# A change to a kernel

A Trainium2 kernel in raw Bass. Each change is traced through the code before it is run; then its result is given, and at the end why.

## The inputs

From the reference program:

~~~python
D_MODEL = 1024
BATCH = 1
SEQ = 256
DEPTH = 2
CTX_LEN = 256
GRID_W = 64
EPS = 1e-6
BR_WIDTH = D_MODEL // 2
N_BRANCH = 3
DA_SUB = 64
DA_VDIM = 2 * DA_SUB
DA_HEADS = BR_WIDTH // DA_VDIM
DA_QK = DA_HEADS * 2 * DA_SUB
BLOCK_Q = 128
ROPE_BASE = 10000.0
ROPE_NF = DA_SUB // 4
HY_WIDTH = BR_WIDTH
HY_SHORT = 3
HY_BANDS = 16
HY_EMB = 1 + 2 * HY_BANDS
HY_HIDDEN = 64
HY_TARGET = 1e-2
HY_FAST_DECAY = 0.3
HY_SLOW_DECAY = 1.5
HY_MIN_DECAY = math.log(HY_TARGET) / HY_SLOW_DECAY
HY_MAX_DECAY = math.log(HY_TARGET) / HY_FAST_DECAY
GM_WIDTH = BR_WIDTH
GM_GROUPS = 8
GM_CHUNK = 128
COL_K = 0
COL_V = COL_K + DA_QK
COL_Q = COL_V + BR_WIDTH
COL_GA = COL_Q + DA_QK
COL_HY = COL_GA + BR_WIDTH
COL_GB = COL_HY + 3 * HY_WIDTH
COL_GM = COL_GB + BR_WIDTH
COL_GC = COL_GM + 2 * GM_WIDTH
COL_MG = COL_GC + BR_WIDTH
COL_END = COL_MG + N_BRANCH * D_MODEL
N_HEADS = 16
HEAD_DIM = 64
ATTN_DIM = N_HEADS * HEAD_DIM
ROT_DIM = HEAD_DIM // 4
ROPE_THETA = 500000.0
D_FF = 2816
def setup_inputs(seed=0):
    out = dict(first_inputs(seed))
    for name, value in second_inputs(seed + 1).items():
        if name != "x":
            out[name + "_2"] = value
    return out
def setup_inputs(seed=0):
    import zlib
    import numpy as np
    out = dict(_drawn_inputs(seed))
    spreads = {}
    factors = {'da_lambda': 5.81,
     'da_subln': 4.72,
     'hy_short_b': 3.471,
     'gm_ln_g': 8.0,
     'gm_ln_b': 8.0,
     'gm_bs': 2.708,
     'ffn1_norm_2': 5.003,
     'mix_norm_2': 7.568,
     'ffn2_norm_2': 5.536,
     'kv_norm_2': 8.0,
     'final_norm_2': 2.722}
    for name, (base, spread) in spreads.items():
        noise = np.random.default_rng([zlib.crc32(name.encode()), seed]).standard_normal(out[name].shape)
        drawn = base * np.exp(spread * noise) if base else spread * noise
        out[name] = __import__('jax').numpy.asarray(drawn.astype(out[name].dtype))
    for name, factor in factors.items():
        out[name] = (out[name] * factor).astype(out[name].dtype)
    return out
~~~

## The kernel

This version passes the check below. Parts that the changes do not touch are left out, as marked.

~~~python
import math
from contextlib import ExitStack
import concourse.bass as bass
import numpy as np
from concourse import mybir
F32 = mybir.dt.float32
F32R = mybir.dt.float32r
ALU = mybir.AluOpType
ACT = mybir.ActivationFunctionType
AX_X = mybir.AxisListType.X
P = 128
T = 256
TT = T // P
D = 1024
KD = D // P
BR = 512
KB = BR // P
DEPTH = 2
FF = 2816
FPAIRS = FF // (2 * P)
HEADS_A, SUB = 4, 64
HEADS_B, HD = 16, 64
SLOT = 1024
RING = 3
SEG = 3 * P
EPS = 1e-6
TWO_PI_HI = 6.28125
TWO_PI_LO = 2 * math.pi - 6.28125
ROUND = 1.5 * 2 ** 23
PI_SAFE = 3.1415925
# ... lines 31 to 34 left out
MERGE_TURN = 3 * (3 + 2)
MERGE_AT = PASS_SLOTS - MERGE_SLOTS - dict(PASS)["wo"]
ADA_SLOTS = 3 * D // P
ADA_TURN = 6
ADA_TURNS = ADA_SLOTS // ADA_TURN
FFN_SLOTS = 3 * FF // P
SCORES, TURN, HEADS_OUT, MISC = 2, 4, 5, 7
COLUMNS = [("cond", 16), ("ada_sum", 2)]
# ... lines 43 to 51 stand in the diff
FILTER_CONSTS = [("dft_sin_k", TT * T), ("dft_nyq", TT * P), ("decay", TT * BR), ("filter_z", T)]
LAYER = [("ln_g", BR), ("ln_b", BR), ("mix_bias", KB * P), ("mix_w", 8 * P)]
FILTER = [("w1", 64), ("w2", 64), ("w3", 2 * BR)]
def places(parts):
    out, at = {}, 0
    for name, n in parts:
        out[name] = (at, at + n)
        at += n
    return out, at
def build(nc, weights, x_in, ctx_in, cols_in, consts_in, filter_consts_in, layer_in, filter_in, lam_in, out):
    col_at, ncols = places(COLUMNS)
# ... lines 63 to 65 left out
    filter_at, nfilter = places(FILTER)
# ... lines 67 to 69 left out
    def stretch(name, dram, n):
        nonlocal stream_len
        start[name] = stream_len
# ... lines 73 to 79 stand in the diff
    stretch("pass1_wo", dram_pass[0] + MERGE_AT + MERGE_SLOTS, 8)
    stretch("ctx_k", dram_pass[1], 4)
    stretch("ctx_v", dram_pass[1] + 8, 4)
    stretch("pass2", dram_pass[1], PASS_SLOTS)
# ... lines 84 to 89 left out
    for name, n in tail:
        stretch(name, dram, n)
# ... lines 92 to 99 left out
    with ctx:
        def sb(name, shape, dt=F32):
            return ctx.enter_context(nc.sbuf_tensor(name, shape, dt))
        def sem(name):
            return ctx.enter_context(nc.semaphore(name))
        PS = ctx.enter_context(nc.psum_tensor("PS", [P, 8, 512], F32))
        raw = sb("raw", [P, RING, SLOT])
# ... lines 107 to 109 left out
        cx = sb("cx", [P, KD, T])
# ... lines 111 to 118 left out
        cols = sb("cols", [P, ncols])
        consts = sb("consts", [P, nconsts])
# ... lines 121 to 125 left out
        zeros = sb("zeros", [P, P], mybir.dt.bfloat16)
        eps = sb("eps", [P, 1])
        c_parts = sb("c_parts", [P, KD, 4], F32R)
        c_act = sb("c_act", [P, 16])
# ... lines 130 to 135 left out
        def col(name, j=0, n=1):
            a = col_at[name][0] + j
            return cols[:, a:a + n]
# ... lines 139 to 144 left out
        def scratch(a, n, **kw):
            return arena[:, a:a + n]
# ... lines 147 to 158 left out
        probs = scratch(2048, 1024).rearrange("p (m n) -> p m n", m=2)
        mixw = scratch(3072, 512)
        mixw_t = scratch(3584, 2048).rearrange("p (b k t) -> p b k t", b=2, k=4)
        head_y = scratch(5632, 1024).rearrange("p (h q d) -> p h q d", h=4, q=2)
        y = scratch(6656, 1024).rearrange("p (k t) -> p k t", k=KB)
        squared = scratch(6656, 1024).rearrange("p (n d) -> p n d", n=8)
        hy = scratch(7680, 3072).rearrange("p (k t) -> p k t", k=12)
        u = hy[:, 4:8, :]
        gu = scratch(0, 1024).rearrange("p (k t) -> p k t", k=KB)
        gv = scratch(1024, 1024).rearrange("p (t c) -> p t c", t=TT)
        gvc = scratch(2048, 1024).rearrange("p (t c) -> p t c", t=TT)
        lnv = scratch(3584, 1024).rearrange("p (t c) -> p t c", t=TT)
        gate_act = scratch(4608, 1024).rearrange("p (b n) -> p b n", b=2)
        gated = scratch(5632, 512)
        u_tok = v[:, 0:2, :]
        prod = k[:, 0:4, :].rearrange("p (a k) t -> p a (k t)", a=2)
        yspec = q[:, :, :].rearrange("p (a k) t -> p a (k t)", a=4)
        hw = q[:, :, :].rearrange("p (d t a) c -> p d t (a c)", d=2, t=TT)
# ... lines 177 to 192 stand in the diff
        act_lo = g_lo[:, 0:4, :].rearrange("p (b f) t -> p b f t", b=2)
# ... lines 194 to 202 stand in the diff
        neg_max = stat[:, 0:8]
        mx = stat[:, 8:16]
        den = stat[:, 16:24]
# ... lines 206 to 215 left out
        lam = stat[:, 76:77]
        wden = stat[:, 80:82]
        signal = stat[:, 82:83]
# ... lines 219 to 224 stand in the diff
        w_used = sem("w_used")
        consts_loaded = sem("consts_loaded")
        x_loaded = sem("x_loaded")
        ctx_loaded = sem("ctx_loaded")
        layer_loaded = sem("layer_loaded")
        filter_loaded = sem("filter_loaded")
# ... lines 231 to 237 left out
        ada_rows_ready = sem("ada_rows_ready")
        ada_turned = sem("ada_turned")
        ada_taken = sem("ada_taken")
        fil_mm = sem("fil_mm")
        fil_arg = sem("fil_arg")
        fil_sin = sem("fil_sin")
# ... lines 244 to 310 left out
        def at(value, i, per):
            return value if i is None else i * per + value
# ... lines 313 to 318 left out
        def sources(p):
            return cx if ON_CTX[p] else x
# ... lines 321 to 334 left out
            return sq_behind if nid_lo == 0 else normed
        def squares_of(nid):
# ... lines 337 to 342 stand in the diff
                    src = weights[bass.ds(i * dper + d, 1)].rearrange("o p n -> (o p) n")
                    sp.wait_ge(w_lo_ready, i * per + (n - RING + 1))
                else:
# ... lines 346 to 351 stand in the diff
                    dm, da = dram_pass[0] + MERGE_AT, dram_pass[1] - ADA_SLOTS
                    with sp.Fori(0, 4) as i:
                        for b in range(3):
                            for j in range(2):
                                load(n0 + 5 * b + j, da + 2 * b + j, i, 15, ADA_TURN)
# ... lines 357 to 359 left out
                first = RING if n0 == 0 else 0
                for j in range(first):
                    load(n0 + j, d0 + j)
                turns_ = (count - first) // RING
                if turns_ > 1:
                    with sp.Fori(0, turns_) as i:
                        for j in range(RING):
                            load(n0 + first + j, d0 + first + j, i)
                    first += turns_ * RING
                for j in range(first, count):
                    load(n0 + j, d0 + j)
# ... lines 371 to 386 stand in the diff
            pool.dma_start(layer[:, :], layer_in[1]).then_inc(layer_loaded, 16)
            pool.wait_ge(out_ready, KD)
# ... lines 389 to 391 left out
        def _(pe):
            def mm3(dst, hi, lo, m_hi_, m_lo_, first, last, **kw):
                pe.matmul(dst, hi, m_hi_, start=first, stop=False, **kw)
                pe.matmul(dst, hi, m_lo_, start=False, stop=False, **kw)
                return pe.matmul(dst, lo, m_hi_, start=False, stop=last, **kw)
            def slot_ready(c, i, per):
                pe.wait_ge(w_lo_ready, at(c + 1, i, per))
            def project(c, dst, i=None, per=0, tiles=None, hi=h_hi, lo=h_lo, nk=KD):
                slot_ready(c, i, per)
                r = c % RING
                for kk in range(nk):
                    if tiles is not None:
# ... lines 404 to 407 left out
                mm.then_inc(w_used, 1)
# ... lines 409 to 411 left out
            def token_pair(c, bank, hi=h_hi, lo=h_lo):
# ... lines 413 to 422 left out
                mm.then_inc(w_used, 2)
            def norm(nid):
                bank = NORM_BANK(nid)
                for c in range(4):
                    pe.wait_ge(sq_ready, 4 * MS_ORDER.index(nid) + c + 1)
                    for kk in (2 * c, 2 * c + 1):
                        mm = pe.matmul(PS[:, bank, 0:T], ones[:, :], squares_of(nid)[:, kk, :], start=(kk == 0),
# ... lines 430 to 433 left out
            def ada(c, turn, m, banks, i=None):
                per = 0 if i is None else MERGE_TURN
                if m == 1 and turn > 0:
                    pe.wait_ge(ada_taken, at(turn, i, 1))
                if m == 2:
                    pe.wait_ge(ada_rows_ready, at(3 * turn + 1, i, 3))
                dst = PS[0:4, banks[m % 2], 0:T]
                for half in range(2):
                    slot_ready(c + half, i, per)
                    r = (c + half) % RING
                    for j in range(4):
                        kk, w = 4 * half + j, slice(j * T, (j + 1) * T)
                        pe.matmul(dst, c_parts[:, kk, :], w_hi[:, r, w], start=(kk == 0), stop=False)
# ... lines 447 to 476 stand in the diff
                for n, (d, t) in enumerate([(0, 0), (0, 1), (1, 0), (1, 1)]):
                    mm = pe.matmul(PS[:, 2, :], ones[:, :], h_sq[:, d, t, :], start=(n == 0), stop=(n == 3))
                mm.then_inc(fil_mm, 1)
            def filter_spectrum(l):
                pe.wait_ge(fil_h, l + 1)
                dft_c = const("dft_cos").rearrange("p (t f) -> p t f", t=TT)
                dft_s = fconst("dft_sin_k").rearrange("p (t f) -> p t f", t=TT)
                dft_n = fconst("dft_nyq").rearrange("p (t f) -> p t f", t=TT)
# ... lines 485 to 494 left out
                mm.then_inc(fil_mm, 1)
# ... lines 496 to 513 left out
            def turn(p, n):
# ... lines 515 to 546 left out
            def run_pass(p):
# ... lines 548 to 620 left out
                each, per, ahead = (5, MERGE_TURN, 2) if p == 1 else (3, 9, 0)
                with pe.Fori(0, 4) as i:
                    for b in range(3):
# ... lines 624 to 634 left out
                        mm.then_inc(w_used, 1)
# ... lines 636 to 650 left out
            def down(c, s, f, i, per, last):
# ... lines 652 to 657 left out
                mm.then_inc(w_used, 1)
            def ffn(n, nid_lo):
# ... lines 660 to 663 left out
                def gate_up(c, s, i, base, tiles=None):
                    pe.wait_ge(gu_free, base if i is None else i * 2 + base)
                    pair(c, 2 * s, i, 12, tiles)
                    pair(c + 2, 2 * s + 1, i, 12)
                def downs(c, s, i, base, last=False):
                    pe.wait_ge(act_ready, base if i is None else i * 2 + base)
                    for f in range(2):
                        down(c + f, s, f, i, 12, last)
                g, a_ = 13 * n, FPAIRS * n
# ... lines 673 to 683 left out
            def scores2(n, unit):
                if unit >= 2:
                    pe.wait_ge(biased_ready, 8 * n + unit - 1)
                for h in range(2):
                    s = slice(HD * h, HD * h + HD)
                    bank = SCORES - 2 * (unit % 2) + h
# ... lines 690 to 740 left out
                        pe.wait_ge(src_ready, 4 * event + j - 1)
                    pair(c0 + 2 * j, 4 + j % 2, hi=g_hi, lo=g_lo,
                         tiles=(lambda kk: (o2_ready, 8 * n + kk + 1)) if j == 0 else None)
# ... lines 744 to 750 stand in the diff
            filter_hidden(1)
            ada_turn(1, 1)
            modulation(2)
            filter_taps(0)
            ada_turn(2, 1)
            modulation(3)
# ... lines 757 to 761 left out
            filter_taps(1)
# ... lines 763 to 811 left out
        def _(act):
            chain = [0]
            def link(ins):
                chain[0] += 1
                ins.then_inc(act_chain, 1)
                act.wait_ge(act_chain, chain[0])
            def split(c, i=None, per=0):
                if i is None and c >= TOTAL:
                    return
                r = c % RING
                if i is None:
                    act.wait_ge(raw_loaded[r], 16 * (c // RING + 1))
                    if c >= RING:
                        act.wait_ge(w_used, c - RING + 1)
                else:
                    act.wait_ge(raw_loaded[r], i * (16 * per // RING) + 16 * (c // RING + 1))
                    act.wait_ge(w_used, i * per + (c - RING + 1))
                nc.scalar.activation(w_hi[:, r, :], raw[:, r, :], ACT.Copy).then_inc(w_hi_ready, 1)
            def splits(c, n=2):
                for j in range(n):
                    split(c + j + RING)
            def squares(nid, src, event=None):
                for c in range(4):
                    if event is None:
                        act.wait_ge(ctx_loaded if src is cx else x_loaded, 16)
                    else:
                        act.wait_ge(src_ready, 4 * event + c + 1)
                    nc.scalar.activation(squares_of(nid)[:, 2 * c:2 * c + 2, :], src[:, 2 * c:2 * c + 2, :],
                                         ACT.Square).then_inc(sq_ready, 1)
# ... lines 841 to 843 left out
            def norm(nid, src, event=None):
                squares(nid, src, event)
                root(nid)
            def high(nid_lo, shift=None, hi=h_hi):
                for kk in range(KD):
                    act.wait_ge(norm_v, KD * nid_lo + kk + 1)
                    if shift is None:
                        ins = nc.scalar.activation(hi[:, kk, :], normed_of(nid_lo)[:, kk, :], ACT.Copy)
                    else:
# ... lines 853 to 866 stand in the diff
                    act.wait_ge(lam_dots, l + 1)
                    nc.scalar.activation(dot_exp, dots, ACT.Exp).then_inc(lam_exp, 1)
            def exps(p, n):
                nk = P * len(key_tiles(p))
                act.wait_ge(nm_ready, 8 * p + n + 1)
                for m in range(2):
                    ins = nc.scalar.activation(probs[:, m, 0:nk], PS[:, SCORES + m, 0:nk], ACT.Exp,
                                               bias=neg_max[:, m:m + 1], scale=SUB ** -0.5,
                                               accum_out=den[:, m:m + 1])
                ins.then_inc(p_ready, 1)
            def head_squares(p, n):
# ... lines 878 to 881 left out
                if n == 7:
                    link(ins)
            def taps(p, j):
                l = LAYER_OF[p]
                act.wait_ge(w_used, start[f"pass{p}"] + part["hy"] + 2 * j + 2)
# ... lines 887 to 908 left out
            def run_pass(p):
# ... lines 910 to 922 left out
                for j in range(2):
                    act.wait_ge(w_used, c0 + part["gu"] + 2 * j + 2)
                    nc.scalar.activation(gu[:, 2 * j:2 * j + 2, :], PS[:, j, :], ACT.Gelu).then_inc(act_evac, 1)
                for j in range(2):
                    act.wait_ge(w_used, c0 + part["gv"] + 2 * j + 2)
# ... lines 928 to 930 left out
                def gates(name, b):
                    for j in range(2):
                        c = c0 + part[name] + 2 * j
                        act.wait_ge(w_used, c + 2)
# ... lines 935 to 948 left out
                each, per, ahead = (5, MERGE_TURN, 2) if p == 1 else (3, 9, 0)
                with act.Fori(0, 4) as i:
                    for b in range(3):
# ... lines 952 to 955 left out
                        act.wait_ge(w_used, i * per + (c + 3))
# ... lines 957 to 959 left out
                act.wait_ge(w_used, start[f"pass{p}_wo"])
# ... lines 961 to 963 left out
            def ffn(n):
                c0 = start[f"ffn{n}"]
                def post(c, s, i, base, sbase):
                    for j in range(3):
                        split(c + j + RING, i, 12)
                    act.wait_ge(gu_free, base if i is None else i * 2 + base)
                    act.wait_ge(w_used, c + 4 if i is None else i * 12 + (c + 4))
# ... lines 971 to 1008 left out
                    take_turned2(n, unit)
                    heads_high(n, unit)
# ... lines 1011 to 1028 stand in the diff
            high(0, lambda kk: mod[:, 0, kk, 1:2])
            keys_queries(0)
            run_pass(0)
            squares(2, x)
# ... lines 1033 to 1035 left out
            act.wait_ge(w_used, start["pass1"])
# ... lines 1037 to 1039 left out
            squares(4, cx, 1)
# ... lines 1041 to 1044 left out
            squares(3, branch_out, OUT_EVENT[1])
# ... lines 1046 to 1081 left out
        def _(dve):
            V = nc.vector
            chain = [0]
            def link(ins):
                chain[0] += 1
                ins.then_inc(dve_chain, 1)
                dve.wait_ge(dve_chain, chain[0])
            def split(c, i=None, per=0):
                if i is None and c >= TOTAL:
                    return
                r = c % RING
                dve.wait_ge(w_hi_ready, c + 1 if i is None else i * per + (c + 1))
                V.tensor_tensor(w_lo[:, r, :], raw[:, r, :], f32(w_hi[:, r, :]), ALU.subtract).then_inc(w_lo_ready, 1)
            def splits(c, n=2):
                for j in range(n):
                    split(c + j + RING)
# ... lines 1098 to 1100 left out
            def norm_split(nid, nid_lo, src, g, shift=None, hi=h_hi, lo=h_lo):
# ... lines 1102 to 1105 left out
                def low(kk):
                    dve.wait_ge(norm_hi, KD * nid_lo + kk + 1)
                    if shift is None:
                        ins = V.tensor_tensor(lo[:, kk, :], normed_of(nid_lo)[:, kk, :], f32(hi[:, kk, :]), ALU.subtract)
                    else:
                        ins = V.scalar_tensor_tensor(lo[:, kk, :], normed_of(nid_lo)[:, kk, :], shift(kk), f32(hi[:, kk, :]),
                                                     ALU.add, ALU.subtract)
# ... lines 1113 to 1119 left out
            def post_norm(p, nid):
# ... lines 1121 to 1123 left out
                for kk in range(KD):
                    ins = V.scalar_tensor_tensor(branch_out[:, kk, :], branch_out[:, kk, :], gate[:, l, kk, w:w + 1], rstd,
                                                 ALU.mult, ALU.mult)
                link(ins)
                for c in range(4):
# ... lines 1129 to 1148 stand in the diff
                for w in range(2):
                    ins = V.tensor_tensor(mod[:, l, :, w], m[:, :, w], col(f"ada_b{l}", 0, 24), ALU.add)
                link(ins)
                for w in range(2):
                    V.scalar_tensor_tensor(gain[:, l, :, w], mod[:, l, KD:2 * KD, w], 1.0, col(f"norm_pre{l}", 0, KD),
                                           ALU.add, ALU.mult)
                    ins = V.tensor_tensor(gate[:, l, :, w], mod[:, l, 2 * KD:3 * KD, w], col(f"norm_post{l}", 0, KD),
# ... lines 1156 to 1178 stand in the diff
                    link(V.tensor_tensor(lam, dot_exp[:, 0:1], dot_exp[:, 1:2], ALU.subtract))
# ... lines 1180 to 1186 stand in the diff
                link(ins)
                link(V.memset(hw[0:1, 1, 0, :], 0.0))
                V.tensor_tensor(h_sum, hw[:, 0, :, :], hw[:, 1, :, :], ALU.add)
                V.tensor_tensor(h_dif, hw[:, 0, :, :], hw[:, 1, :, :], ALU.subtract).then_inc(fil_h, 1)
# ... lines 1191 to 1197 stand in the diff
                V.tensor_tensor(spec_ny[:, l, :], PS[:, 3, :], conv_rs, ALU.mult).then_inc(fil_taken, 1)
            def rope_turn(n, dst, cos, sin):
                def two(t):
# ... lines 1201 to 1204 left out
                link(V.tensor_tensor(rope_b.rearrange("p (k t) -> p k t", k=2),
                                     PS[:, MISC, :].rearrange("p (k t) -> p k t", k=2), two(sin), ALU.mult))
                V.tensor_tensor(dst, rope_a.rearrange("p (k t) -> p k t", k=2), rope_b.rearrange("p (k t) -> p k t", k=2),
                                ALU.add).then_inc(rope_out, 1)
            def take_values(c, bank, dst, done):
                dve.wait_ge(w_used, c + 2)
                V.tensor_copy(dst, PS[:, bank, :].rearrange("p (t c) -> p t c", t=TT)).then_inc(done, 1)
            def softmax_max(p, n):
                nk = P * len(key_tiles(p))
                dve.wait_ge(sc_done, 8 * p + n + 1)
                link(V.reduce_max(mx[:, 0:2], PS[:, SCORES:SCORES + 2, 0:nk], AX_X))
                V.tensor_scalar(neg_max[:, 0:2], mx[:, 0:2], -(SUB ** -0.5), None, ALU.mult).then_inc(nm_ready, 1)
            def softmax_mix(p, n):
# ... lines 1218 to 1222 left out
                V.scalar_tensor_tensor(mixw[:, 0:nk], probs[:, 1, 0:nk], wden[:, 0:1], mixw[:, 0:nk], ALU.mult,
                                       ALU.add).then_inc(mixw_ready, 1)
            def short_conv(p, j):
                l = LAYER_OF[p]
                dve.wait_ge(tap_ready, 6 * p + j + 1)
                def outer(tap, out_tokens, in_tokens):
                    for a_ in range(2):
                        f = 2 * j + a_
                        z = PS[:, j % 2, a_ * T:(a_ + 1) * T]
                        ins = V.scalar_tensor_tensor(hy[:, f, out_tokens], z[:, in_tokens], col(f"short_w{l}", 12 * tap + f),
# ... lines 1233 to 1235 left out
                outer(2, slice(0, T - 1), slice(1, T)).then_inc(dve_evac, 1)
# ... lines 1237 to 1247 left out
            def keys_queries(p, behind_second=None):
# ... lines 1249 to 1253 left out
                for j in range(4):
# ... lines 1255 to 1262 left out
                    else:
                        dve.wait_ge(w_used, c + 2)
# ... lines 1265 to 1271 left out
            def run_pass(p):
# ... lines 1273 to 1303 left out
                for t in range(TT):
                    ins = V.scalar_tensor_tensor(gvc[:, t, :], ln_sum[:, t:t + 1].to_broadcast([P, BR]), -1.0 / BR, gv[:, t, :],
# ... lines 1306 to 1316 left out
                V.tensor_tensor(yi, yi, prod, ALU.add).then_inc(yspec_ready, 1)
# ... lines 1318 to 1321 left out
                for t in range(TT):
                    ins = V.scalar_tensor_tensor(gvc[:, t, :], gvc[:, t, :], ln_rs[:, t:t + 1], row("ln_g"), ALU.mult,
                                                 ALU.mult)
                link(ins)
                for t in range(TT):
                    ins = V.tensor_tensor(lnv[:, t, :], gvc[:, t, :], row("ln_b"), ALU.add)
                ins.then_inc(lnv_ready, 1)
                dve.wait_ge(conv_done, p + 1)
                for c in range(KB):
                    ins = V.scalar_tensor_tensor(y[:, c, :], u[:, c, :], col(f"conv_bias{l}", c),
# ... lines 1332 to 1343 left out
                each, per, ahead = (5, MERGE_TURN, 2) if p == 1 else (3, 9, 0)
                with dve.Fori(0, 4) as i:
                    for b in range(3):
# ... lines 1347 to 1356 left out
                        if b >= 1:
# ... lines 1358 to 1360 left out
                            V.tensor_tensor(m, m, term, ALU.add).then_inc(merge_added, 1)
# ... lines 1362 to 1367 left out
            def take_branch_sum(p, j):
                c = start[f"pass{p}_wo"] + 2 * j
                dve.wait_ge(w_used, c + 2)
# ... lines 1371 to 1373 left out
            def rope_copy(n, bank, c):
                dve.wait_ge(w_used, c + 2)
                if n >= 2:
                    dve.wait_ge(rope_rot, n - 1)
                V.tensor_copy(rope_raw[:, n % 2, :], PS[:, bank, :]).then_inc(rope_in, 1)
                dve.wait_ge(rope_in, n + 1)
            def ffn(n):
                c0 = start[f"ffn{n}"]
                V.memset(signal, 0.0).then_inc(gu_free, 2)
                def post(c, s, i, pr):
# ... lines 1384 to 1387 left out
                    dve.wait_ge(silu_ready, at(b, i, 2))
                    V.tensor_tensor(act_f, silu[:, s, :], PS[:, 2 * s + 1, :], ALU.mult).then_inc(gu_free, 1)
                    dve.wait_ge(gu_free, at(13 * n + 2 + pr + 1, i, 2))
# ... lines 1391 to 1393 left out
                    dve.wait_ge(act_hi_ready, at(b, i, 2))
# ... lines 1395 to 1410 left out
                dve.wait_ge(w_used, c0 + FFN_SLOTS)
                for j in range(4):
                    s = slice(2 * j, 2 * j + 2)
                    V.scalar_tensor_tensor(x[:, s, :], PS[:, 4 + j, :].rearrange("p (k t) -> p k t", k=2), 0.5, x[:, s, :],
                                           ALU.mult, ALU.add).then_inc(src_ready, 1)
            def softmax2(n, unit, table):
                b = unit % 2
                bank = SCORES - 2 * b
                dve.wait_ge(sc2_done, 8 * n + unit + 1)
                bias = const(table).rearrange("p (o s) -> p o s", o=1).to_broadcast([P, 2, SEG])
                V.scalar_tensor_tensor(biased[:, b, :, :], PS[:, bank:bank + 2, 0:SEG], HD ** -0.5, bias, ALU.mult,
                                       ALU.add).then_inc(biased_ready, 1)
# ... lines 1423 to 1459 left out
            def out_proj(name):
                c0 = start[name]
                for j in range(4):
                    s = slice(2 * j, 2 * j + 2)
                    dve.wait_ge(w_used, c0 + 2 * j + 2)
                    V.tensor_tensor(x[:, s, :], x[:, s, :], PS[:, 4 + j % 2, :].rearrange("p (k t) -> p k t", k=2),
                                    ALU.add).then_inc(src_ready, 1)
# ... lines 1467 to 1470 left out
            V.memset(zeros[:, :], 0.0)
            V.memset(eps[:, :], EPS).then_inc(ones_ready, 1)
            dve.wait_ge(cond_act, 1)
            cond = c_act[:, :].rearrange("p (k w) -> p k w", w=2)
# ... lines 1475 to 1500 stand in the diff
            run_pass(0)
            for j in range(4):
# ... lines 1503 to 1508 left out
            norm_split(4, 2, cx, lambda kk: gain[:, 1, kk, 1:2], lambda kk: mod[:, 1, kk, 1:2], g_hi, g_lo)
            for j in range(1, 4):
                take_branch_sum(1, j)
            for j in range(2):
                c = start["ctx_k"] + 2 * j
                dve.wait_ge(w_used, c + 2)
# ... lines 1515 to 1554 left out
def constants():
# ... lines 1556 to 1558 left out
    def rotary(width, ang_of, perm_name, cos_name, sin_name):
        cos, sin, perm = np.ones((P, T)), np.zeros((P, T)), np.zeros((P, P))
        for i in range(P):
# ... lines 1562 to 1564 left out
            ang, first, half = found
# ... lines 1566 to 1572 left out
    def axial(i):
        axis, rest = divmod(i, 2 * nf)
        half, fr = divmod(rest, nf)
# ... lines 1576 to 1578 left out
    def partial(i):
# ... lines 1580 to 1582 left out
        half, fr = divmod(i, half_dim)
# ... lines 1584 to 1596 left out
    sign = np.where(t % 2 == 0, 1.0, -1.0)
    out["dft_cos"] = tiled(np.cos(w))
    s = -np.sin(w)
# ... lines 1600 to 1603 left out
    ny = np.cos(w)[:, 0:P].copy()
    ny[:, 0] = sign
    out["dft_nyq"] = tiled(ny)
    weight = np.where(t == 0, 1.0, 2.0)[:, None] / (2 * T)
    re, im = weight * np.cos(w), -weight * np.sin(w)
    im[0, :] = sign / (2 * T)
    out["idft"] = tiled(np.concatenate([re, im], axis=0))
    lin = np.linspace(0.0, 1.0, T)
    lo, hi = math.log(1e-2) / 1.5, math.log(1e-2) / 0.3
    out["decay"] = tiled(np.exp(-lin[:, None] * np.abs(np.linspace(lo, hi, BR))[None, :]))
# ... lines 1614 to 1620 stand in the diff
    g = {n: np.asarray(a) for n, a in inputs.items()}
    slots = []
    def tiles(w, lo=0, hi=None):
        w = w[:, lo:hi]
        for c in range(0, w.shape[1], P):
            slots.append(w[:, c:c + P].reshape(KD, P, P).transpose(1, 0, 2).reshape(P, SLOT))
    def token(w, lo=0, hi=None):
        w = w[:, lo:hi]
        for c in range(0, w.shape[1], T):
            for r in range(0, D, D // 2):
                slots.append(w[r:r + D // 2, c:c + T].reshape(4, P, T).transpose(1, 0, 2).reshape(P, SLOT))
    for l in range(DEPTH):
# ... lines 1633 to 1668 left out
    weights = np.stack(slots)
    def column(v):
        return v.reshape(-1, P).T
    def padded(v, rows):
        return np.concatenate([v, np.zeros((rows - v.shape[0], v.shape[1]), v.dtype)], axis=0)
# ... lines 1674 to 1679 stand in the diff
        cols[f"norm_post{l}"] = column(g["norm_post"][l])
        cols[f"ada_b{l}"] = column(g["ada_b"][l])
        cols[f"subln{l}"] = column(g["da_subln"][l])
# ... lines 1683 to 1692 stand in the diff
        mix_bias = np.repeat(g["gm_bs"][l].reshape(KB, 2, 1, P), SUB, axis=2).reshape(KB, P, P)
        layers.append(np.concatenate([np.broadcast_to(g["gm_ln_g"][l], (P, BR)), np.broadcast_to(g["gm_ln_b"][l], (P, BR)),
                                      mix_bias.transpose(1, 0, 2).reshape(P, -1),
                                      g["gm_ws"][l].transpose(2, 0, 1).reshape(P, -1)], axis=1))
        filters.append(np.concatenate([padded(g["hy_f_w1"][l], 64), g["hy_f_w2"][l], g["hy_f_w3"][l]], axis=1))
        lams.append(np.broadcast_to(g["da_lambda"][l].reshape(-1), (P, 4 * SUB)))
    consts, filter_consts = constants()
    def stream(a):
# ... lines 1701 to 1707 stand in the diff
    from concourse.bass_utils import run_bass_kernel_spmd
    nc = bacc.Bacc("TRN2", target_bir_lowering=False, num_devices=1)
# ... lines 1710 to 1715 left out
    res = np.asarray(r.results[0]["out"])
    return np.ascontiguousarray(res.transpose(2, 1, 0).reshape(1, T, D))
~~~

## The check

Each version is built for the chip and then run in the instruction-level simulator with its race detector on. The run must end, and the outputs must be finite and agree with the reference within bounds. A version can fail by a data race, a semaphore race, a deadlock, NaN or inf, wrong values, a read of memory that it has not written, or a refusal by the build. The simulator fills memory that was never written with NaN and refuses most reads of bytes that still belong to an earlier tile.

## Change 1, to the kernel above

~~~diff
--- before.py
+++ after.py
@@ -43,9 +43,9 @@
 for _l in range(DEPTH):
     COLUMNS += [(f"norm_pre{_l}", KD), (f"norm_post{_l}", KD), (f"ada_b{_l}", 24), (f"subln{_l}", 1),
                 (f"short_w{_l}", 36), (f"short_b{_l}", 12), (f"conv_bias{_l}", KB),
-                (f"filter_b1{_l}", 1), (f"filter_b2{_l}", 1), (f"freq0{_l}", 1), (f"freq1{_l}", 1),
                 (f"ffn1{_l}", KD), (f"mix{_l}", KD), (f"ffn2{_l}", KD)]
 COLUMNS += [("kv_norm", KD), ("final_norm", KD)]
+COLUMNS += [("filter_b1", 1), ("filter_b2", 1), ("freq0", 1), ("freq1", 1)]
 CONSTS = [("ident", P), ("perm_a", P), ("perm_b", P), ("cos_a", T), ("sin_a", T), ("cos_b", T),
           ("sin_b", T), ("bias_dilated", SEG), ("bias_causal", SEG), ("dft_cos", TT * T),
           ("dft_sin_u", TT * T), ("idft", 4 * T)]
@@ -73,7 +73,6 @@
         stretches.append((stream_len, dram, n))
         stream_len += n
     dram_pass = [ADA_SLOTS, 2 * ADA_SLOTS + PASS_SLOTS]
-    stretch("ada0", 0, ADA_SLOTS)
     stretch("pass0", dram_pass[0], PASS_SLOTS)
     stretch("pass1", dram_pass[0], MERGE_AT)
     stretch("pass1_merge", None, MERGE_SLOTS + ADA_SLOTS)
@@ -177,16 +176,18 @@
         h_sum = k[:, 0:4, :].rearrange("p (t a) c -> p t (a c)", t=TT)
         h_dif = k[:, 4:8, :].rearrange("p (t a) c -> p t (a c)", t=TT)
         h_sq = v[:, :, :].rearrange("p (d t) c -> p d t c", d=2)
-        fil = scratch(0, DEPTH * nfilter).rearrange("p (l n) -> p l n", l=DEPTH)
-        arg = scratch(2304, 512).rearrange("p (l n) -> p l n", l=DEPTH)
-        turns = scratch(2816, 512).rearrange("p (l n) -> p l n", l=DEPTH)
-        hid1 = scratch(3328, 512).rearrange("p (l n) -> p l n", l=DEPTH)
-        hid2 = scratch(3840, 512).rearrange("p (l n) -> p l n", l=DEPTH)
+        fil = scratch(0, nfilter)
+        arg = scratch(2304, T)
+        turns = scratch(2816, T)
+        hid1 = scratch(3328, T)
+        hid2 = scratch(3840, T)
         lam_rows = scratch(4608, 512).rearrange("p (l n) -> p l n", l=DEPTH)
         fconsts = scratch(5120, nfconsts)
         conv_rt = scratch(7168, BR)
         conv_rs = conv_rt
         ada_rows = scratch(9728, 3 * T)
+        ada_raw = [raw[:, 0, :], raw[:, 1, :], raw[:, 2, :], scratch(8192, SLOT)]
+        ada_raw += [x[:, 4 * j:4 * j + 4, :].rearrange("p k t -> p (k t)") for j in range(2)]
         silu = scratch(4608, 1024).rearrange("p (b n) -> p b n", b=2)
         act_f = scratch(5632, 512)
         act_hi = g_hi[:, 0:4, :].rearrange("p (b f) t -> p b f t", b=2)
@@ -194,9 +195,9 @@
         biased = scratch(2048, 4 * SEG).rearrange("p (b h n) -> p b h n", b=2, h=2)
         probs2 = scratch(3584, 4 * SEG).rearrange("p (b h n) -> p b h n", b=2, h=2)
         probs2_t = scratch(5120, 4 * SEG).rearrange("p (b h n) -> p b h n", b=2, h=2)
-        def filt(l, name, rows):
+        def filt(l, name):
             a, b = filter_at[name]
-            return fil[0:rows, l, a:b]
+            return fil[64 * l:64 * l + 64, a:b]
         def fconst(name):
             a, b = fconst_at[name]
             return fconsts[:, a:b]
@@ -219,6 +220,8 @@
         by_layer = stat[:, 84:88].rearrange("p (l n) -> p l n", l=DEPTH)
         neg_lam = by_layer[:, :, 0:1]
         subln_g = by_layer[:, :, 1:2]
+        ada_loaded = [sem(f"ada_loaded{j}") for j in range(ADA_TURN)]
+        ada_used = sem("ada_used")
         raw_loaded = [sem(f"raw_loaded{r}") for r in range(RING)]
         w_hi_ready = sem("w_hi_ready")
         w_lo_ready = sem("w_lo_ready")
@@ -337,6 +340,12 @@
             return sq_behind if nid in (0, 1) else sq
         @block.sync
         def _(sp):
+            for turn in range(ADA_TURNS):
+                for j in range(ADA_TURN):
+                    n = turn * ADA_TURN + j
+                    if turn >= 1:
+                        sp.wait_ge(ada_used, n - ADA_TURN + 1)
+                    sp.dma_start(ada_raw[j], weights[n]).then_inc(ada_loaded[j], 16)
             def load(n, d, i=None, per=RING, dper=RING):
                 r = n % RING
                 if i is not None:
@@ -346,6 +355,8 @@
                     src = weights[d]
                     if n >= RING:
                         sp.wait_ge(w_lo_ready, n - RING + 1)
+                    else:
+                        sp.wait_ge(ada_used, ADA_SLOTS - ADA_TURN + n + 1)
                 sp.dma_start(raw[:, r, :], src).then_inc(raw_loaded[r], 16)
             for n0, d0, count in stretches:
                 if d0 is None:
@@ -371,16 +382,15 @@
         @block.gpsimd
         def _(pool):
             pool.dma_start(cols[:, :], cols_in).then_inc(cols_loaded, 16)
-            for l in range(DEPTH):
-                pool.dma_start(fil[0:64, l, :], filter_in[l]).then_inc(filter_loaded, 16)
+            pool.dma_start(fil, filter_in).then_inc(filter_loaded, 16)
             pool.dma_start(fconsts, filter_consts_in).then_inc(filter_loaded, 16)
-            pool.wait_ge(w_used, ADA_TURN)
+            pool.wait_ge(ada_used, ADA_TURN)
             pool.dma_start(consts[:, :], consts_in).then_inc(consts_loaded, 16)
             for l in range(DEPTH):
                 pool.dma_start(lam_rows[:, l, :], lam_in[l]).then_inc(lam_loaded, 16)
-            pool.wait_ge(w_used, 2 * ADA_TURN)
+            pool.wait_ge(ada_used, 2 * ADA_TURN)
             pool.dma_start(cx[:, :, :], ctx_in).then_inc(ctx_loaded, 16)
-            pool.wait_ge(w_used, ADA_SLOTS)
+            pool.wait_ge(ada_used, ADA_SLOTS)
             pool.dma_start(x[:, :, :], x_in).then_inc(x_loaded, 16)
             pool.dma_start(layer[:, :], layer_in[0]).then_inc(layer_loaded, 16)
             pool.wait_ge(src_ready, 16)
@@ -447,30 +457,44 @@
                         mm = pe.matmul(dst, c_parts[:, kk, :], w_lo[:, r, w], start=False, stop=(kk == KD - 1))
                     mm.then_inc(w_used, 1)
             def ada_turn(turn, bank, i=None):
+                rows = 2 if i is None else 4
                 pe.wait_ge(ada_rows_ready, at(3 * turn + 3, i, 3))
                 for j in range(6):
-                    mm = pe.matmul(PS[:, bank, 2 * j:2 * j + 2], ada_rows[0:4, j * P:(j + 1) * P], col("ada_sum", 0, 2)[0:4, :],
+                    mm = pe.matmul(PS[:, bank, 2 * j:2 * j + 2], ada_rows[0:rows, j * P:(j + 1) * P],
+                                   col("ada_sum", 0, 2)[0:rows, :],
                                    start=True, stop=True)
                 mm.then_inc(ada_turned, 1)
             def modulation(turn):
                 for m in range(3):
-                    ada(ADA_TURN * turn + 2 * m, turn, m, (0, 1))
+                    if m == 1 and turn > 0:
+                        pe.wait_ge(ada_taken, turn)
+                    if m == 2:
+                        pe.wait_ge(ada_rows_ready, 3 * turn + 1)
+                    for half in range(2):
+                        pe.wait_ge(ada_loaded[2 * m + half], 16 * (turn + 1))
+                        for j in range(4):
+                            kk = 4 * half + j
+                            mm = pe.matmul(PS[0:2, m % 2, 0:T], c_act[:, 2 * kk:2 * kk + 2],
+                                           ada_raw[2 * m + half][:, j * T:(j + 1) * T], start=(kk == 0), stop=(kk == KD - 1))
+                        mm.then_inc(ada_used, 1)
             def filter_hidden(n):
                 for l in range(DEPTH):
+                    rows = slice(64 * l, 64 * l + 64)
                     if n == 0:
-                        lhs, rhs = filt(l, "w1", 33), fconst("filter_z")[0:33, :]
+                        lhs, rhs = filt(l, "w1"), fconst("filter_z")[rows, :]
                     else:
-                        pe.wait_ge(fil_sin, l + 1)
-                        lhs, rhs = filt(l, "w2", 64), hid1[0:64, l, :]
-                    pe.matmul(PS[0:64, 4 + 2 * n + l, 0:T], lhs, rhs, start=True, stop=True).then_inc(fil_mm, 1)
+                        pe.wait_ge(fil_sin, 1)
+                        lhs, rhs = filt(l, "w2"), hid1[rows, :]
+                    mm = pe.matmul(PS[rows, 2 + n, 0:T], lhs, rhs, start=True, stop=True)
+                mm.then_inc(fil_mm, 1)
             def filter_taps(l):
-                pe.wait_ge(fil_sin, DEPTH + l + 1)
+                pe.wait_ge(fil_sin, 2)
                 if l == 1:
                     pe.wait_ge(fil_taken, 1)
                 for d in range(2):
                     for t in range(TT):
-                        mm = pe.matmul(PS[:, 4 + 2 * d + t, :], hid2[0:64, l, t * P:(t + 1) * P],
-                                       filt(l, "w3", 64)[:, d * BR:(d + 1) * BR], start=True, stop=True)
+                        mm = pe.matmul(PS[:, 4 + 2 * d + t, :], hid2[64 * l:64 * l + 64, t * P:(t + 1) * P],
+                                       filt(l, "w3")[:, d * BR:(d + 1) * BR], start=True, stop=True)
                 mm.then_inc(fil_mm, 1)
             def filter_energy(l):
                 pe.wait_ge(fil_sq, l + 1)
@@ -744,7 +768,7 @@
             pe.wait_ge(ones_ready, 1)
             pe.wait_ge(cond_ready, 1)
             modulation(0)
-            pe.wait_ge(filter_loaded, 16 * (1 + DEPTH))
+            pe.wait_ge(filter_loaded, 32)
             filter_hidden(0)
             ada_turn(0, 1)
             modulation(1)
@@ -853,14 +877,13 @@
                         ins = nc.scalar.activation(hi[:, kk, :], normed_of(nid_lo)[:, kk, :], ACT.Identity, bias=shift(kk))
                     ins.then_inc(norm_hi, 1)
             def sines(n):
-                for l in range(DEPTH):
-                    act.wait_ge(fil_arg, DEPTH * n + l + 1)
-                    nc.scalar.activation((hid1, hid2)[n][0:64, l, :], arg[0:64, l, :], ACT.Sin).then_inc(fil_sin, 1)
+                act.wait_ge(fil_arg, n + 1)
+                nc.scalar.activation((hid1, hid2)[n], arg, ACT.Sin).then_inc(fil_sin, 1)
             def tap_squares(l):
                 act.wait_ge(fil_h, l + 1)
                 nc.scalar.activation(h_sq[:, :, :, :], hw[:, :, :, :], ACT.Square).then_inc(fil_sq, 1)
             def tap_roots(l):
-                act.wait_ge(fil_mm, [6, 9][l])
+                act.wait_ge(fil_mm, [4, 7][l])
                 nc.scalar.activation(conv_rt, PS[:, 2, :], ACT.Sqrt, scale=float(D)).then_inc(fil_rt, 1)
             def lambdas():
                 for l in range(DEPTH):
@@ -1011,18 +1034,15 @@
             act.wait_ge(ones_ready, 1)
             act.wait_ge(cols_loaded, 16)
             nc.scalar.activation(c_act[:, :], col("cond", 0, 16), ACT.Silu).then_inc(cond_act, 1)
+            sines(0)
+            sines(1)
+            tap_squares(0)
+            tap_roots(0)
+            lambdas()
+            act.wait_ge(ada_rows_ready, 3 * ADA_TURNS)
+            squares(0, cx)
             for c in range(RING):
                 split(c)
-            splits(0, ADA_TURN + 2)
-            sines(0)
-            splits(ADA_TURN + 2, ADA_TURN)
-            sines(1)
-            splits(2 * ADA_TURN + 2, ADA_TURN)
-            tap_squares(0)
-            splits(3 * ADA_TURN + 2, ADA_TURN - 2)
-            squares(0, cx)
-            tap_roots(0)
-            lambdas()
             root(0)
             tap_squares(1)
             tap_roots(1)
@@ -1129,20 +1149,21 @@
                     s = slice(2 * c, 2 * c + 2)
                     V.tensor_tensor(dst[:, s, :], dst[:, s, :], branch_out[:, s, :], ALU.add).then_inc(src_ready, 1)
             def ada_piece(c, turn, m, banks, i=None):
-                per = 0 if i is None else MERGE_TURN
-                dve.wait_ge(w_used, at(c + 2, i, per))
+                if i is None:
+                    dve.wait_ge(ada_used, ADA_TURN * turn + 2 * m + 2)
+                else:
+                    dve.wait_ge(w_used, at(c + 2, i, MERGE_TURN))
                 if m == 0 and turn > 0:
                     dve.wait_ge(ada_turned, at(turn, i, 1))
-                V.tensor_copy(ada_rows[0:4, m * T:(m + 1) * T], PS[0:4, banks[m % 2], 0:T]).then_inc(ada_rows_ready, 1)
+                n = 2 if i is None else 4
+                V.tensor_copy(ada_rows[0:n, m * T:(m + 1) * T], PS[0:n, banks[m % 2], 0:T]).then_inc(ada_rows_ready, 1)
             def ada_take(turn, bank, i=None):
                 dve.wait_ge(ada_turned, at(turn + 1, i, 1))
                 dst = mod_raw[:, 12 * turn:12 * turn + 12] if i is None else mod_raw[:, bass.ds(i * 12, 12)]
                 V.tensor_copy(dst, PS[:, bank, 0:12]).then_inc(ada_taken, 1)
-            def modulation(turn, first, end):
-                for m in range(first, end):
-                    c = ADA_TURN * turn + 2 * m
-                    splits(c)
-                    ada_piece(c, turn, m, (0, 1))
+            def modulation(turn):
+                for m in range(3):
+                    ada_piece(None, turn, m, (0, 1))
             def mod_vectors(l):
                 dve.wait_ge(ada_taken, ADA_TURNS * (l + 1))
                 m = mod_raw[:, :].rearrange("p (f w) -> p f w", w=2)
@@ -1156,23 +1177,19 @@
                                           ALU.mult)
                 link(ins)
             def sine_args(n):
-                for l in range(DEPTH):
-                    dve.wait_ge(fil_mm, DEPTH * n + l + 1)
-                    a_ = arg[0:64, l, :]
-                    t_ = turns[0:64, l, :]
-                    link(V.tensor_scalar(a_, PS[0:64, 4 + 2 * n + l, 0:T], col(f"filter_b{n + 1}{l}")[0:64, :],
-                                         col(f"freq{n}{l}")[0:64, :], ALU.add, ALU.mult))
-                    link(V.tensor_scalar(t_, a_, 1 / (2 * math.pi), ROUND, ALU.mult, ALU.add))
-                    link(V.tensor_scalar(t_, t_, -ROUND, None, ALU.add))
-                    link(V.scalar_tensor_tensor(a_, t_, -TWO_PI_HI, a_, ALU.mult, ALU.add))
-                    link(V.scalar_tensor_tensor(a_, t_, -TWO_PI_LO, a_, ALU.mult, ALU.add))
-                    V.tensor_scalar(a_, a_, PI_SAFE, -PI_SAFE, ALU.min, ALU.max).then_inc(fil_arg, 1)
+                dve.wait_ge(fil_mm, n + 1)
+                link(V.tensor_scalar(arg, PS[:, 2 + n, 0:T], col(f"filter_b{n + 1}"), col(f"freq{n}"), ALU.add, ALU.mult))
+                link(V.tensor_scalar(turns, arg, 1 / (2 * math.pi), ROUND, ALU.mult, ALU.add))
+                link(V.tensor_scalar(turns, turns, -ROUND, None, ALU.add))
+                link(V.scalar_tensor_tensor(arg, turns, -TWO_PI_HI, arg, ALU.mult, ALU.add))
+                link(V.scalar_tensor_tensor(arg, turns, -TWO_PI_LO, arg, ALU.mult, ALU.add))
+                V.tensor_scalar(arg, arg, PI_SAFE, -PI_SAFE, ALU.min, ALU.max).then_inc(fil_arg, 1)
             def lambdas():
                 dve.wait_ge(lam_loaded, 16 * DEPTH)
                 for l in range(DEPTH):
                     lam_init = 0.8 - 0.6 * math.exp(-0.3 * l)
                     lp = lam_rows[:, l, :].rearrange("p (a b d) -> p a b d", a=2, b=2)
-                    t_ = turns[:, l, 0:2 * SUB].rearrange("p (a d) -> p a d", a=2)
+                    t_ = turns[:, 0:2 * SUB].rearrange("p (a d) -> p a d", a=2)
                     link(V.tensor_tensor(t_, lp[:, :, 0, :], lp[:, :, 1, :], ALU.mult))
                     V.reduce_sum(dots, t_, AX_X).then_inc(lam_dots, 1)
                     dve.wait_ge(lam_exp, l + 1)
@@ -1180,7 +1197,7 @@
                     V.tensor_scalar(neg_lam[:, l, :], lam, -1.0, -lam_init, ALU.mult, ALU.add)
                     link(V.tensor_scalar(subln_g[:, l, :], col(f"subln{l}"), 1.0 - lam_init, None, ALU.mult))
             def filter_taps(l):
-                dve.wait_ge(fil_mm, [5, 8][l])
+                dve.wait_ge(fil_mm, [3, 6][l])
                 dec = fconst("decay").rearrange("p (t c) -> p t c", t=TT)
                 for d in range(2):
                     ins = V.tensor_tensor(hw[:, d, :, :], PS[:, 4 + 2 * d:6 + 2 * d, :], dec, ALU.mult)
@@ -1191,7 +1208,7 @@
             def filter_spectrum(l):
                 dve.wait_ge(fil_rt, l + 1)
                 link(V.reciprocal(conv_rs, conv_rt))
-                dve.wait_ge(fil_mm, [7, 10][l])
+                dve.wait_ge(fil_mm, [5, 8][l])
                 both = conv_rs.rearrange("p (o c) -> p o c", o=1).to_broadcast([P, 2, BR])
                 V.tensor_tensor(spec_re[:, l, :, :], PS[:, 4:6, :], both, ALU.mult)
                 V.tensor_tensor(spec_im[:, l, :, :], PS[:, 6:8, :], both, ALU.mult)
@@ -1475,26 +1492,23 @@
             V.tensor_copy(c_parts[:, :, 0:2], cond).then_inc(cond_hi, 1)
             dve.wait_ge(cond_hi, 1)
             V.tensor_tensor(c_parts[:, :, 2:4], cond, f32(c_parts[:, :, 0:2]), ALU.subtract).then_inc(cond_ready, 1)
-            for c in range(RING):
-                split(c)
-            modulation(0, 0, 3)
+            modulation(0)
+            sine_args(0)
             ada_take(0, 1)
-            modulation(1, 0, 1)
-            sine_args(0)
-            modulation(1, 1, 3)
+            modulation(1)
+            sine_args(1)
             ada_take(1, 1)
-            modulation(2, 0, 1)
-            sine_args(1)
-            modulation(2, 1, 3)
+            modulation(2)
+            filter_taps(0)
             ada_take(2, 1)
-            modulation(3, 0, 1)
-            filter_taps(0)
-            modulation(3, 1, 3)
             lambdas()
+            modulation(3)
             filter_spectrum(0)
             ada_take(3, 1)
             mod_vectors(0)
             filter_taps(1)
+            for c in range(RING):
+                split(c)
             norm_split(0, 0, cx, lambda kk: gain[:, 0, kk, 1:2], lambda kk: mod[:, 0, kk, 1:2])
             filter_spectrum(1)
             keys_queries(0)
@@ -1614,7 +1628,7 @@
     wpos = (2.0 * math.pi / T) * t[None, :]
     bands = np.linspace(1e-4, 15, 16)[:, None]
     z = np.concatenate([lin[None, :], np.cos(bands * wpos), -np.sin(bands * wpos)], axis=0)
-    out["filter_z"] = np.concatenate([z, np.zeros((P - 33, T))], axis=0)
+    out["filter_z"] = np.tile(np.concatenate([z, np.zeros((64 - 33, T))], axis=0), (DEPTH, 1))
     return [np.ascontiguousarray(np.concatenate([out[n].astype(f) for n, _ in part], axis=1))
             for part in (CONSTS, FILTER_CONSTS)]
 def pack(inputs):
@@ -1674,6 +1688,9 @@
     cols = {"cond": np.stack([column(g["c"][0]), column(g["c_ctx"])], axis=2).reshape(P, 16),
             "ada_sum": padded(np.tile(np.eye(2, dtype=np.float32), (2, 1)), P),
             "kv_norm": column(g["kv_norm_2"]), "final_norm": column(g["final_norm_2"])}
+    for name, v in (("filter_b1", g["hy_f_b1"]), ("filter_b2", g["hy_f_b2"]), ("freq0", g["hy_f_freq"][:, 0]),
+                    ("freq1", g["hy_f_freq"][:, 1])):
+        cols[name] = v.reshape(P, 1)
     layers, filters, lams = [], [], []
     for l in range(DEPTH):
         cols[f"norm_pre{l}"] = column(g["norm_pre"][l])
@@ -1683,10 +1700,6 @@
         cols[f"short_w{l}"] = column(g["hy_short_w"][l].reshape(-1))
         cols[f"short_b{l}"] = column(g["hy_short_b"][l])
         cols[f"conv_bias{l}"] = column(g["hy_bias"][l])
-        cols[f"filter_b1{l}"] = padded(g["hy_f_b1"][l][:, None], P)
-        cols[f"filter_b2{l}"] = padded(g["hy_f_b2"][l][:, None], P)
-        cols[f"freq0{l}"] = padded(g["hy_f_freq"][l, 0][:, None], P)
-        cols[f"freq1{l}"] = padded(g["hy_f_freq"][l, 1][:, None], P)
         cols[f"ffn1{l}"] = column(g["ffn1_norm_2"][l])
         cols[f"mix{l}"] = column(g["mix_norm_2"][l])
         cols[f"ffn2{l}"] = column(g["ffn2_norm_2"][l])
@@ -1701,7 +1714,7 @@
         return np.ascontiguousarray(a[0].T.reshape(KD, P, T).transpose(1, 0, 2))
     return {"weights": weights, "x_in": stream(g["x"]), "ctx_in": stream(g["ctx"]),
             "cols_in": np.ascontiguousarray(np.concatenate([cols[n] for n, _ in COLUMNS], axis=1)),
-            "consts_in": consts, "filter_consts_in": filter_consts, "layer_in": np.stack(layers), "filter_in": np.stack(filters),
+            "consts_in": consts, "filter_consts_in": filter_consts, "layer_in": np.stack(layers), "filter_in": np.concatenate(filters, axis=0),
             "lam_in": np.stack(lams)}
 def kernel(**inputs):
     import concourse.bacc as bacc
~~~

### Trace

1. The diff, hunk by hunk.
 - COLUMNS: per-layer filter biases and frequencies become four shared one-wide columns.
 - Stretches: `ada0` leaves the ring stream.
 - Views: `fil`, `arg`, `turns`, `hid1`, `hid2` stack the layers on partitions 0-63 and 64-127. `ada_raw` is new: three `raw` slots, arena 8192-9215, two halves of `x`.
 - `filt`: selects by partition.
 - Semaphores: `ada_loaded[0..5]` and `ada_used`.
 - SP: a 24-load prologue, and ring loads 0-2 wait on `ada_used`.
 - Pool: one filter DMA; waits move from `w_used` to `ada_used`.
 - PE: `modulation` multiplies fp32 `c_act` by `ada_raw` into bank 0 or 1; `filter_hidden` uses bank 2+n; `filter_taps` waits `fil_sin` 2; `filter_loaded` wait is 32.
 - ACT: one sine per n; `tap_roots` waits `[4, 7]`; a new order with the splits at the end.
 - DVE: `ada_piece` on `ada_used`; `modulation(turn)` whole; one `sine_args` chain; waits `[3, 6]` and `[5, 8]`; a new main order.
 - Host: `filter_z` tiled, columns and `filter_in` concatenated.

2. Arena space. `fil` is 64+64+1024 = 1152 columns, 0-1151. `arg` is 2304-2559, `turns` 2816-3071, `hid1` 3328-3583, `hid2` 3840-4095, `lam_rows` 4608-5119. `fconsts` is 512+256+1024+256 = 2048, so 5120-7167. `conv_rt` is 7168-7679. The new slot is 8192-9215 and `ada_rows` is 9728-10495. These views are disjoint.

3. Does the prologue overwrite a slot still being read? For n=6, SP waits `ada_used` 1; PE increments once per half, so slot 0 was consumed. For n=23 the wait is 18, slot 17, buffer 5. PE waits `ada_loaded[2 * m + half]` at `16 * (turn + 1)`, with one load in flight per semaphore, so the Trainium skill's DMA rule (only the full 16 means landed) is met. Ring load 0 waits 24-6+0+1 = 19, which is slot 18, the last user of `raw[:, 0, :]`; load 2 waits 21. `x_in` waits 24. Closed.

4. Does removing 24 slots disturb the ring? 24 is a multiple of RING = 3, so slot residues stay, and the printed waits use `start[...]`, which shifts along with `w_used`. The prologue's ada loads do not touch `raw_loaded`, so `16 * (c // RING + 1)` still counts. Any left-out constants are not judged.

5. Bank reuse in `modulation`. m=0 and m=2 use bank 0, m=1 uses bank 1. m=2 waits `ada_rows_ready` at 3*turn+1, after the m=0 copy. m=1 waits `ada_taken` at turn, after bank 1's turned columns were read. `ada_turn` waits 3*turn+3, so the m=1 and m=2 copies are done before bank 1 is rewritten and before the next m=0. Closed for overwriting.

6. Operands of the first matmuls. `c_act[:, 2 * kk:2 * kk + 2]` is [128, 2] and the moving slice [128, 256], both fp32, output `PS[0:2, m % 2, 0:T]`. `c_act` is written by ACT, which raises `cond_act`; DVE waits on it and raises `cond_ready`, and PE waits on that. With two output rows, `ada_sum` rows 0:2 are an identity of size two; `ada_rows[0:2]` is the part copied. Closed.

7. Stacked filter. Layer 1 uses partitions 64-127 for lhs, rhs and output. `w1` is padded to 64 rows and `filter_z` rows 33-63 are zero, tiled twice, so K=64 adds zeros. Both layers write bank 2+n, on partitions 0-63 and 64-127, so the quadrants are separate. The skill's PSUM page measures collisions per bank and quadrant, though it also quotes a vendor caution about row tiles in one bank. No fault is established. `arg` is rewritten by `sine_args(1)` only after `fil_mm` 2, and PE raised that after `fil_sin` 1. Closed.

8. Count of `fil_mm`. `filter_hidden(0)` gives 1, `filter_hidden(1)` gives 2, `filter_taps(0)` gives 3, energy 4, spectrum 5, then 6, 7, 8 for layer 1. These match `[3, 6]`, `[4, 7]` and `[5, 8]`.

9. Do the reordered queues make progress? PE runs modulation(0), hidden(0), `ada_turn(0, 1)`, modulation(1), `filter_hidden(1)`, `ada_turn(1, 1)`, `modulation(2)`, `filter_taps(0)`, `ada_turn(2, 1)`, `modulation(3)`, then left-out lines, then `filter_taps(1)`.
 Turn 0: DVE copies three pieces (`ada_rows_ready` 3), `sine_args(0)` meets `fil_mm` 1, `ada_take(0, 1)` gives `ada_taken` 1.
 Turn 1: PE m=1 passes; DVE reaches 6; hidden(1) passes on `fil_sin` 1; `sine_args(1)` meets `fil_mm` 2; `ada_taken` 2.
 Turn 2: DVE reaches 9; PE taps(0) passes on `fil_sin` 2; DVE `filter_taps(0)` meets `fil_mm` 3; `ada_taken` becomes 3.

10. Next on DVE is `lambdas()`, now ahead of `modulation(3)`. It raises `lam_dots` 1 and then executes `dve.wait_ge(lam_exp, l + 1)`, that is 1. Only ACT's `lambdas()` raises `lam_exp`. ACT's order is `sines(0)`, `sines(1)`, `tap_squares(0)`, `tap_roots(0)`, `lambdas()`. `tap_squares(0)` passes after DVE's `fil_h`. `tap_roots(0)` executes `act.wait_ge(fil_mm, [4, 7][l])`, so it needs 4.

11. Can `fil_mm` reach 4 before DVE's `modulation(3)`? PE has given only 3 before `modulation(3)`; the energy group must be issued after it, since no printed call precedes it. In `modulation(3)`, m=0 runs, m=1 runs on `ada_taken` 3, and m=2 executes `pe.wait_ge(ada_rows_ready, 3 * turn + 1)`, that is 10. The count is 9. The tenth increment is the m=0 copy of DVE's `modulation(3)`, queued behind `lambdas()`.

12. The cycle is closed: DVE `lam_exp` 1 → ACT `fil_mm` 4 → PE `ada_rows_ready` 10 → DVE `modulation(3)`. Could the old order have allowed it? There DVE finished `modulation(3, 1, 3)` before `lambdas()`, so PE was free to reach the energy group. ACT's chain of `tap_roots(0)` before `lambdas()` existed there too, but without this edge. `ada_used` stops at 22, so ring load 2 may pass but `x_in` at 24 never does.

13. Weighing. The stacked PSUM tiles and the slots in `x` showed no fault. The circular wait does not depend on timing: every schedule reaches it, early in the kernel and before any output. The forecast is a deadlock over `lam_exp`, `fil_mm` and `ada_rows_ready`.

Verdict before the run: it deadlocks (chance of passing: 3 in 100).

### Result

The version deadlocked.

~~~text
DeadlockException: Deadlock detected!
simulate(): machine quiescent with 17 timeline(s) still parked — deadlock:
  core 0 I-12144: parked on SemWait { wait: SyncWait { sync_type: semaphore, id: 128, ant_name: Some("fil_mm"), wait_mode: sem_ge_imm, wait_value: Some(4), wait_reg: None }, receive_overhead_ns: 8 }
  core 0 I-14619: parked on SemWait { wait: SyncWait { sync_type: semaphore, id: 137, ant_name: Some("lam_exp"), wait_mode: sem_ge_imm, wait_value: Some(1), wait_reg: None }, receive_overhead_ns: 7 }
[cut]
~~~

## Trying a fix

Steps 10 to 12 found this fault. The `fil_mm` wait for 4 is ACT's `tap_roots(0)`, and the `lam_exp` wait for 1 is DVE's `lambdas()`, moved ahead of `modulation(3)`. The cut message hides PE's wait. The repair must put DVE's turn 3 copies before `lambdas()`.

~~~diff
--- before.py
+++ after.py
@@ -1502,6 +1502,6 @@
             filter_taps(0)
             ada_take(2, 1)
+            modulation(3)
             lambdas()
-            modulation(3)
             filter_spectrum(0)
             ada_take(3, 1)
~~~

DVE now raises `ada_rows_ready` to 12 before it waits on `lam_exp`. PE can finish `modulation(3)` and likely issues the energy group next, so `fil_mm` reaches 4 and ACT goes on to its `lambdas()`. No count or space changes, and `lambdas()` again stands just before `filter_spectrum(0)`, as before the change. The risk is a fault that the deadlock hid: the reuse of `x` and arena 8192-9215, the stacked tiles, or a left-out wait. These traced clean where printed. Chance of passing: 86 in 100.

The patched version passed the check.

The run confirms that this order completes, but nothing about a chip, where the patched version was not run. It cures the fault and gives up only the earlier place of DVE's `lambdas()`. "The repair must put DVE's turn 3 copies before `lambdas()`" is too strong: by the printed waits, ACT's `lambdas()` above `tap_roots(0)` would also break the cycle. The forecast's "likely issues the energy group next" guessed at left-out lines.

## Why change 1 failed

A `wait_ge` parks everything behind it in its engine's queue, so the waits and each queue's program order together must contain no cycle; this follows from the code. Before the change, DVE ran `modulation(3, 1, 3)` before `lambdas()`, which made the same ACT order harmless. A chip would hang too: the Trainium skill's page on debugging hangs names unsatisfiable semaphore waits as a cause.

The trace in hindsight. The forecast of the deadlock was right, for the real cause. Steps 10 to 12 decided it and hold. Step 11 places the energy group in left-out lines, but the printed calls up to `modulation(3)` are contiguous, so it must come later. Step 12's count of 22 holds: 18 from three turns plus two pieces of two halves. Step 7's doubt about both layers writing one PSUM bank is unchanged in the patched version, whose pass settles nothing about the chip.

To carry over. When a block that waits on another engine is moved ahead of work that any other engine needs, follow the awaited engine's queue back from the increment and check that no earlier wait there depends, directly or through other queues, on the work now behind the moved block.
